# A change to a kernel

A Trainium2 kernel in raw Bass. Each change is traced through the code before it is run; then its result is given, and at the end why.

## The inputs

From the reference program:

~~~python
D_MODEL = 1024
BATCH = 1
SEQ = 512
DEPTH = 1
D_MIX = D_MODEL
CONV_CH = D_MIX // 2
CONV_GROUPS = 8
CONV_K = 3
ATT_HEADS = 8
ATT_W = D_MIX - CONV_CH
HEAD_DIM = ATT_W // ATT_HEADS
Q_BLOCK = 128
PROJ_COLS = 3 * CONV_CH + 3 * ATT_W + ATT_HEADS
PEER_HEADS = 8
N_KEYS = 128
N_EXPERTS = N_KEYS * N_KEYS
PEER_TOPK = 16
D_KEY = 256
TOKEN_CHUNK = 128
EPS = 1e-6
kernel_name = "hymba_conv_fox_peer_adaln_block"
_drawn_inputs = setup_inputs
def setup_inputs(seed: int = 0) -> dict:
    key = jax.random.key(seed)
    ks = jax.random.split(key, 17)
    nrm = jax.random.normal
    f32 = jnp.float32
    return {
        "x": nrm(ks[0], (BATCH, SEQ, D_MODEL), f32),
        "c": nrm(ks[1], (BATCH, D_MODEL), f32),
        "w_ada": nrm(ks[2], (DEPTH, D_MODEL, 6 * D_MODEL), f32) * (0.5 * D_MODEL ** -0.5),
        "b_ada": 0.01 * nrm(ks[3], (DEPTH, 6 * D_MODEL), f32),
        "norm1_g": 1.0 + 0.02 * nrm(ks[4], (DEPTH, D_MODEL), f32),
        "w_in": nrm(ks[5], (DEPTH, D_MODEL, PROJ_COLS), f32) * D_MODEL ** -0.5,
        "b_fgate": jax.random.uniform(ks[6], (DEPTH, ATT_HEADS), f32, 1.0, 4.0),
        "conv_w": nrm(ks[7], (DEPTH, CONV_K, CONV_CH), f32) * CONV_K ** -0.5,
        "q_norm_g": 1.0 + 0.02 * nrm(ks[8], (DEPTH, HEAD_DIM), f32),
        "k_norm_g": 1.0 + 0.02 * nrm(ks[9], (DEPTH, HEAD_DIM), f32),
        "w_out": nrm(ks[10], (DEPTH, D_MIX, D_MODEL), f32) * D_MIX ** -0.5,
        "norm2_g": 1.0 + 0.02 * nrm(ks[11], (DEPTH, D_MODEL), f32),
        "w_peer_q": nrm(ks[12], (DEPTH, D_MODEL, PEER_HEADS * D_KEY), f32) * D_MODEL ** -0.5,
        "sub_keys_1": nrm(ks[13], (DEPTH, N_KEYS, D_KEY // 2), f32) * (D_KEY // 2) ** -0.5,
        "sub_keys_2": nrm(ks[14], (DEPTH, N_KEYS, D_KEY // 2), f32) * (D_KEY // 2) ** -0.5,
        "expert_u": nrm(ks[15], (DEPTH, N_EXPERTS, D_MODEL), f32) * D_MODEL ** -0.5,
        "expert_v": nrm(ks[16], (DEPTH, N_EXPERTS, D_MODEL), f32) * 0.5,
    }
def setup_inputs(seed=0):
    import zlib
    import numpy as np
    out = dict(_drawn_inputs(seed))
    spreads = {}
    factors = {'b_ada': 3.659,
     'norm1_g': 4.715,
     'q_norm_g': 64.0,
     'k_norm_g': 64.0,
     'norm2_g': 39.632,
     'b_fgate': 16.799}
    for name, (base, spread) in spreads.items():
        noise = np.random.default_rng([zlib.crc32(name.encode()), seed]).standard_normal(out[name].shape)
        drawn = base * np.exp(spread * noise) if base else spread * noise
        out[name] = __import__('jax').numpy.asarray(drawn.astype(out[name].dtype))
    for name, factor in factors.items():
        out[name] = (out[name] * factor).astype(out[name].dtype)
    return out
~~~

## The kernel

This version passes the check below. Parts that the changes do not touch are left out, as marked.

~~~python
from contextlib import ExitStack
import concourse.bass as bass
from concourse import mybir
F32 = mybir.dt.float32
F32R = mybir.dt.float32r
BF16 = mybir.dt.bfloat16
U32 = mybir.dt.uint32
ALU = mybir.AluOpType
ACT = mybir.ActivationFunctionType
AX = mybir.AxisListType
P = 128
D = 1024
T = 512
DK = D // P
TT = T // P
HEADS = 8
HD = 64
CT = 4
TOPK = 16
NK = 128
# ... lines 21 to 24 left out
RING = 4
LINE = 1024
AREA = 107 * 1024 + 256
C_V, C_Q, C_CONV, C_OUT, C_PEER, C_U, C_E = 0, 4, 12, 24, 32, 48, 176
# ... lines 29 to 41 left out
POOL_LO = 4
U_A2, U_B, U_C = 36, 44, 116
BODY_CHUNKS = 12
BODY_GROUPS = 8
# ... lines 46 to 55 stand in the diff
            return ctx.enter_context(nc.sbuf_tensor(name, shape, dt))
        def sem(name):
            return ctx.enter_context(nc.semaphore(name))
        mod = sb("mod", [P, ADA], F32)
# ... lines 60 to 77 left out
        sm = sb("sm", [P, SM_N], F32)
        silu = sb("silu", [P, 3, DK], F32)
        gqs = sb("gqs", [P, 1], F32)
# ... lines 81 to 83 left out
        def at(name, kib, shape, dt):
            n = 4 if dt != BF16 else 2
            for d in shape[1:]:
                n *= d
            assert area + kib * 1024 + n <= area + AREA, (name, area, kib, n)
            return nc.alloc_sbuf_tensor_at(name, shape, dt, offset=int(area + kib * 1024))
# ... lines 90 to 94 left out
        fz = at("fz", 56, [HEADS, 6, T], F32)
        qsq_hi = at("qsq_hi", 8, [P, 2, T], F32R)
        qsq_lo = at("qsq_lo", 12, [P, 2, T], F32R)
# ... lines 98 to 116 stand in the diff
        hraw = at("hraw", 97.25, [P, 2, T], F32)
        hfull = at("hfull", 101.25, [P, 2, T], F32)
        sq2 = at("sq2", 56, [P, 2, T], F32)
# ... lines 120 to 165 left out
        ps = ctx.enter_context(nc.psum_tensor("ps", [P, 8, 512], F32))
        tok = ps[:, 5, 0:4 * TAKE_GROUPS * TOK_GROUP].rearrange("p (m n) -> p m n", m=4)
        raw_loaded = [sem(f"raw_loaded{s}") for s in range(RING)]
        hi_ready = sem("hi_ready")
        lo_ready = sem("lo_ready")
# ... lines 171 to 175 left out
        consts = sem("consts")
# ... lines 177 to 180 left out
        ada1_done = sem("ada1_done")
# ... lines 182 to 192 left out
        ahi_ready = sem("ahi_ready")
# ... lines 194 to 197 left out
        wfg_lo_ready = sem("wfg_lo_ready")
        v_taken = sem("v_taken")
        fg_done = sem("fg_done")
# ... lines 201 to 208 stand in the diff
        head_ones_ready = sem("head_ones_ready")
# ... lines 210 to 217 stand in the diff
        exp_ready = sem("exp_ready")
        probs_ready = sem("probs_ready")
        pt_done = sem("pt_done")
# ... lines 221 to 261 left out
        QK_BANKS = (0, 1, 2, 7)
        def sh(part, k):
            return mod[:, part * DK + k:part * DK + k + 1]
        before, twice = 2, (2, 5)
# ... lines 266 to 293 left out
        def _(sp):
            def load(c, slot, lo_before):
                if lo_before is not None:
                    sp.wait_ge(lo_ready, lo_before)
                sp.dma_start(raw[:, slot, :], w_front[c]).then_inc(raw_loaded[slot], 16)
            def load_values(e, s):
                if isinstance(e, int) and e + 3 < POOL_LO:
                    sp.wait_ge(lo_ready, C_E + e + 4)
                else:
                    sp.wait_ge(value_lo_ready, e + (4 - POOL_LO))
                slot = (s + 3) % RING
                sp.dma_start(raw[:, slot, :], w_front[C_E + 7 + e]).then_inc(raw_loaded[slot], 16)
            def load_front(c):
                load(c, c % RING, c - RING + 1 if c >= RING else None)
            sp.dma_start(sm[:, :], small).then_inc(small_in, 16)
            sp.dma_start(xt[:, :, :], x_t).then_inc(x_in, 16)
            def ada_rows(k, part):
                return w_ada[k * P:(k + 1) * P, part * D:(part + 1) * D]
            for half in range(2):
                for k in range(DK):
                    rows = w_ada[k * P:(k + 1) * P, 0:2 * D].rearrange("p (s c) -> p s c", s=2)
                    sp.dma_start(ada1[:, half * DK + k, :].rearrange("p (s c) -> p s c", s=2),
# ... lines 316 to 319 left out
                    load_front(0)
                    load_front(1)
            load_front(3)
# ... lines 323 to 330 stand in the diff
                    sp.wait_ge(ada2_used, a - ADA_RING + 1)
                sp.dma_start(ada2[:, a % ADA_RING, :], ada_rows(a % DK, LATE_PARTS[a // DK]))\
# ... lines 333 to 338 stand in the diff
                    load_front(C_CONV + n + RING)
                for a in tiles[ADA_RING:]:
                    ada_load(a)
# ... lines 342 to 347 left out
            def u_step(e, q, s):
                load(C_U + 7 + e, (s + 3) % RING, C_U + 4 + e)
                sp.wait_ge(gelu_done, e + 3)
                sp.dma_start(gelu_dram[e], gout[:, s, :]).then_inc(gelu_stored[s], 16)
            def gate_store(b, buf):
                sp.wait_ge(scat_added, 8 * b + 10)
                sp.dma_start(gate_dram.rearrange("g p b n -> b p g n")[b],
                             gblock[:, buf, :].rearrange("p (g n) -> p g n", n=GROUP * TOK_BLOCK))\
                  .then_inc(gate_stored[buf], 16)
            with sp.Fori(0, U_B // RING) as i:
                for s in range(RING):
                    u_step(i * RING + s, i, s)
            with sp.Fori(0, (U_C - U_B) // BODY_CHUNKS) as i:
# ... lines 361 to 365 left out
            def gin_load(e, s):
                sp.dma_start(gin[:, s, :], gelu_dram[e][:, 0:DENSE]).then_inc(gin_in[s], 16)
            def gate_load(g, buf):
                sp.dma_start(gates[:, buf, :, :], gate_dram[g]).then_inc(gate_in[buf], 16)
            for b in range(2):
                sp.wait_ge(gate_stored[b], 16 * (DENSE // TOK_BLOCK // 2 + 1))
            for b in range(2):
                gate_load(b, b)
            for s in range(RING):
                sp.wait_ge(gelu_stored[s], 32)
# ... lines 376 to 378 left out
            for s in range(RING):
                sp.wait_ge(gelu_stored[s], 16 * (NK // RING + 1))
            def next_gin(e, s):
                sp.wait_ge(prod_ready, e + 3)
                gin_load(e + RING + 2, (s + 2) % RING)
            def v_step(e, s, gin=True, chunk=True, group=None):
                if group is not None:
                    sp.wait_ge(prod_ready, e + GROUP)
# ... lines 387 to 391 left out
            for e in range(2):
                sp.wait_ge(prod_ready, e + 1)
# ... lines 394 to 396 left out
            with sp.Fori(1, NK // 8 - 1) as i:
# ... lines 398 to 401 left out
            for j in range(DK):
                sp.wait_ge(out_ready, j + 1)
                sp.dma_start(out_t[j * P:(j + 1) * P, :], xt[:, j, :]).then_inc(stored, 16)
            sp.wait_ge(stored, 16 * DK)
        @block.gpsimd
        def _(pool):
            g = nc.gpsimd
            g.memset(ones[:, :], 1.0).then_inc(consts, 1)
            g.memset(ident[:, :], 0.0).then_inc(consts, 1)
            g.memset(identb[:, :], 0.0).then_inc(consts, 1)
            g.memset(head_ones[:, :], 0.0).then_inc(consts, 1)
            g.memset(maskb[:, :], 0.0).then_inc(consts, 1)
            g.memset(zbuf[:, 0:2], 0.0).then_inc(consts, 1)
            g.iota(iota_key[:, :], [[1, NK]], base=0, channel_multiplier=0,
                   allow_small_or_imprecise_dtypes=True).then_inc(consts, 1)
            g.iota(iota_slot[:, :], [[1, TOPK]], base=0, channel_multiplier=0,
                   allow_small_or_imprecise_dtypes=True).then_inc(consts, 1)
            pool.wait_ge(consts, 8)
            g.affine_select(out=ident[:, :], in_=ident[:, :], compare_op=ALU.not_equal, fill=1.0, base=0,
                            pattern=[[-1, P]], channel_multiplier=1).then_inc(consts, 1)
            g.affine_select(out=identb[:, :], in_=identb[:, :], compare_op=ALU.not_equal, fill=1.0, base=0,
                            pattern=[[-1, P]], channel_multiplier=1).then_inc(consts, 1)
            g.affine_select(out=maskb[:, :], in_=maskb[:, :], compare_op=ALU.is_ge, fill=MASKED, base=0,
                            pattern=[[-1, P]], channel_multiplier=1).then_inc(consts, 1)
            for b in range(P // HD):
                part = slice(b * HD, (b + 1) * HD)
                pool.wait_ge(consts, 11 + b)
                g.memset(head_ones[part, part], 1.0).then_inc(consts, 1)
            def lo_part(c, s):
# ... lines 431 to 443 stand in the diff
            for c in range(RING):
                lo_part(c, c)
                if c < DK // 4:
                    for k in (2 * c, 2 * c + 1):
# ... lines 448 to 454 stand in the diff
                if n >= ROWS:
                    pool.wait_ge(row_added, n - ROWS + 1)
                g.indirect_dma_start(rows[:, n % ROWS, :], None, w_front.rearrange("c p n -> (c p) n"),
# ... lines 458 to 462 left out
            for e in range(POOL_LO):
                lo_part(C_E + e, e)
# ... lines 465 to 482 left out
        def _(act):
            a = nc.scalar
            def split(c, slot, loads, used):
# ... lines 486 to 488 left out
                a.activation(whi[:, slot, :], raw[:, slot, :], ACT.Copy).then_inc(hi_ready, 1)
# ... lines 490 to 498 left out
            a.activation(silu[:, 0, :], sm[:, SM_C:SM_C + DK], ACT.Exp, scale=-1.0).then_inc(exp_c, 1)
# ... lines 500 to 504 left out
            def modulated_hi(n, k, part):
                act.wait_ge(hraw_ready, n * DK + k + 1)
                if n == 0 and k < DK // 2:
# ... lines 508 to 512 left out
                    a.activation(ahi[:, k, :], hfull[:, k % 2, :], ACT.Copy).then_inc(ahi_ready, 1)
                    return
                a.activation(ahi[:, k, :], (hraw, hraw2)[n][:, k % 2, :], ACT.Identity, bias=sh(part, k)).then_inc(ahi_ready, 1)
# ... lines 516 to 530 left out
            a.activation(wfg_hi[:, :], wfg[:, :], ACT.Copy).then_inc(wfg_hi_ready, 1)
            act.wait_ge(consts, 13)
            a.activation(head_ones_r[:, :], head_ones[:, :], ACT.Copy).then_inc(head_ones_ready, 1)
            for c in range(C_V + 1, C_Q):
                split_front(c + 3)
            act.wait_ge(chunk_used, C_Q)
            for t in range(TT):
                a.activation(vt[:, t, :], ps[:, t, :], ACT.Copy).then_inc(v_taken, 1)
# ... lines 539 to 542 left out
            def head_root(i):
                act.wait_ge(qss_ready, i + 1)
                if i >= 2:
                    act.wait_ge(qk_ready, i - 1)
                a.activation(std[:, i % 2, :], ps[:, 3 + i % 2, :], ACT.Sqrt, bias=eps[:, :], scale=1.0 / HD)\
                 .then_inc(qstd_ready, 1)
            for i in range(2 * CT):
                split_front(C_Q + i + 3)
                act.wait_ge(chunk_used, C_Q + i + 1)
                if i >= 2:
                    act.wait_ge(qsq_lo_ready, i - 1)
                a.activation(sq[:, i % 2, :], ps[:, QK_BANKS[i % 4], :], ACT.Square).then_inc(qsq_ready, 1)
                if i >= 2:
                    act.wait_ge(qss_ready, i - 1)
                act.wait_ge(qsq_ready, i + 1)
# ... lines 558 to 569 stand in the diff
                if n % 3 == 0:
                    if i >= 1:
                        act.wait_ge(z_ready, i)
                    a.activation(cgate[:, :], ps[:, conv_bank(n), :], ACT.Copy).then_inc(cgate_ready, 1)
                elif n % 3 == 2:
                    act.wait_ge(yconv_ready, i + 1)
                    a.activation(yhi[:, i, :], yconv[:, :], ACT.Copy).then_inc(yconv_hi, 1)
            split_front(C_CONV + 3)
            head_root(2 * CT - 1)
# ... lines 579 to 588 stand in the diff
                        if h >= 2:
                            act.wait_ge(pv_done, h - 1)
                        a.activation(probs_t[k][:, :], ps[:, 4 + k % 2, k * P:T], ACT.Copy).then_inc(pt_taken, 1)
                if h < HEADS:
                    act.wait_ge(max_ready, h + 1)
                    for q in range(TT):
                        pr = probs[h % 2][q]
                        a.activation(pr[:, :], pr[:, :], ACT.Exp, bias=stat[:, h % 2, 1, q:q + 1],
# ... lines 597 to 604 stand in the diff
                if h >= 2 and h % 2 == 0:
                    act.wait_ge(pv_done, h)
                    a.activation(yhi[:, CT + h // 2 - 1, :], ps[:, 6, :], ACT.Copy).then_inc(att_hi, 1)
# ... lines 608 to 616 left out
            def scores_take(c):
# ... lines 618 to 620 left out
                a.activation(scores[:, c % SCORE_RING, :], ps[:, 2 + c % 2, :], ACT.Copy).then_inc(scores_taken, 1)
            for c in range(2 * PH):
# ... lines 623 to 626 left out
                a.activation(pq[:, c % 2, :], ps[:, c % 2, :], ACT.Copy).then_inc(pq_taken, 1)
# ... lines 628 to 635 left out
            with act.Fori(0, U_A2 // RING) as i:
# ... lines 637 to 640 left out
            for e in range(U_A2, U_B):
                u_step(e, e // RING, e % RING)
                if e == U_A2 + 1:
                    act.wait_ge(slots_done, 1)
                    a.activation(gate_hi[:, 0:DENSE], ps[:, 2, 0:DENSE], ACT.Copy).then_inc(gate_hi_ready, 1)
            def take_scatter(g, s):
                for half in range(2):
                    act.wait_ge(scat_done, g * 2 + (half + 5))
                    a.activation(group_gates(s, half), group_sums(0, half), ACT.Copy).then_inc(scat_hi_taken, 1)
            with act.Fori(0, (U_C - U_B) // BODY_CHUNKS) as i:
# ... lines 651 to 656 left out
            with act.Fori(U_C // RING, NK // RING - 1) as i:
                for s in range(RING):
                    u_step(i * RING + s, i, s)
            def prod_hi(e, s, used):
                act.wait_ge(prod_ready, e + 1)
                if used:
                    act.wait_ge(chunk_used, e + (C_E - RING + 1))
                a.activation(phi[:, s % RING, :], prod[:, s % 2, :], ACT.Copy).then_inc(phi_ready, 1)
# ... lines 665 to 680 left out
        def _(dve):
# ... lines 682 to 689 left out
            v.tensor_tensor(silu[:, 0, :], sm[:, SM_C:SM_C + DK], silu[:, 2, :], ALU.mult).then_inc(silu_ready, 1)
# ... lines 691 to 700 left out
            def make_hraw(n, k):
                if n == 0 and 2 <= k < DK // 2 + 2:
                    dve.wait_ge(ahi_ready, k - 1)
                elif k >= 2:
                    dve.wait_ge(*lo_parts(n, k - 2))
                v.scalar_tensor_tensor((hraw, hraw2)[n][:, k % 2, :], xt[:, k, :], gs[:, n, k:k + 1],
                                       (rstd, rstd2)[n][:, :],
                                       ALU.mult, ALU.mult).then_inc(hraw_ready, 1)
            def make_alo(n, k, part):
                dve.wait_ge(ahi_ready, n * DK + k + 1)
                v.scalar_tensor_tensor(alo[:, k, :], (hraw, hraw2)[n][:, k % 2, :], sh(part, k),
                                       ahi[:, k, :].bitcast(F32),
                                       ALU.add, ALU.subtract).then_inc(alo_ready, 1)
# ... lines 714 to 726 left out
            def take_mod(n, done, bank=7):
                first = LATE_PARTS[n] * DK
                dve.wait_ge(adasum_done, done)
                v.tensor_tensor(mod[:, first:first + DK], ps[:, bank, first:first + DK],
                                sm[:, SM_BADA + first:SM_BADA + first + DK], ALU.add).then_inc(mod_ready, 1)
# ... lines 732 to 736 left out
            def first_mod(half):
                def columns(x):
                    return x.rearrange("p (s k) -> p s k", s=2)[:, :, half * DK // 2:(half + 1) * DK // 2]
                dve.wait_ge(ada1_done, half + 1)
                v.tensor_tensor(columns(mod[:, 0:2 * DK]), columns(ps[:, 7, 0:2 * DK]),
                                columns(sm[:, SM_BADA:SM_BADA + 2 * DK]), ALU.add).then_inc(mod_ready, 1)
                dve.drain()
                k0 = half * DK // 2
                v.scalar_tensor_tensor(gs[:, 0, k0:k0 + DK // 2], mod[:, DK + k0:DK + k0 + DK // 2], 1.0,
                                       sm[:, SM_G1 + k0:SM_G1 + k0 + DK // 2], ALU.add, ALU.mult)
# ... lines 747 to 759 left out
            v.tensor_tensor(wfg_lo[:, :], wfg[:, :], wfg_hi[:, :].bitcast(F32), ALU.subtract).then_inc(wfg_lo_ready, 1)
            dve.wait_ge(fg_done, 1)
            v.tensor_scalar(fz[:, 0, :], ps[0:HEADS, 5, :], sm[0:HEADS, SM_BF:SM_BF + 1], None, ALU.add)
            dve.drain()
            v.tensor_scalar(fz[:, 1, :], fz[:, 0, :], -1.0, None, ALU.mult)
# ... lines 765 to 768 left out
            v.tensor_tensor(fz[:, 0, :], fz[:, 4, :], fz[:, 5, :], ALU.subtract)
            v.memset(fz[:, 1, :], 1.0)
            dve.drain()
            v.tensor_tensor_scan(neg_f[:, :], fz[:, 1, :], fz[:, 0, :], 0.0, ALU.mult, ALU.add)\
             .then_inc(neg_f_ready, 1)
            def head_squares_lo(i):
# ... lines 775 to 777 left out
                v.tensor_tensor(qsq_lo[:, i % 2, :], sq[:, i % 2, :], qsq_hi[:, i % 2, :].bitcast(F32), ALU.subtract)\
                 .then_inc(qsq_lo_ready, 1)
            def head_normed(i):
                dve.drain()
# ... lines 782 to 800 stand in the diff
                if n % 3 == 1:
                    dve.wait_ge(cgate_ready, i + 1)
                    dve.wait_ge(chunk_used, C_CONV + n + 1)
                    v.tensor_tensor(zbuf[:, 2:T + 2], ps[:, conv_bank(n), :], cgate[:, :], ALU.mult).then_inc(z_ready, 1)
                    dve.drain()
                    w = [sm[:, SM_CW + 3 * i + k:SM_CW + 3 * i + k + 1] for k in range(3)]
                    v.tensor_scalar(taps[:, :], zbuf[:, 0:T], w[0], None, ALU.mult)
                    for k in (1, 2):
                        dve.drain()
                        v.scalar_tensor_tensor(taps[:, :], zbuf[:, k:T + k], w[k], taps[:, :], ALU.mult, ALU.add)
                    dve.drain()
                elif n % 3 == 2:
                    dve.wait_ge(chunk_used, C_CONV + n + 1)
                    v.tensor_tensor(yconv[:, :], ps[:, conv_bank(n), :], taps[:, :], ALU.mult).then_inc(yconv_ready, 1)
            def conv_lo(n):
                i = n // 3
                if n % 3 == 2:
                    dve.wait_ge(yconv_hi, i + 1)
                    v.tensor_tensor(ylo[:, i, :], yconv[:, :], yhi[:, i, :].bitcast(F32), ALU.subtract)\
# ... lines 820 to 827 left out
            def heads_lo(pair):
                k = CT + pair
                dve.wait_ge(att_hi, pair + 1)
                v.tensor_tensor(ylo[:, k, :], ps[:, 6, :], yhi[:, k, :].bitcast(F32), ALU.subtract)\
                 .then_inc(att_lo, 1)
# ... lines 833 to 845 stand in the diff
                    v.tensor_scalar(stat[:, b, 1, :], stat[:, b, 0, :], -1.0, None, ALU.mult).then_inc(max_ready, 1)
                if h >= 3 and h % 2 == 1:
                    heads_lo(h // 2 - 1)
                for n in chunks_to_take(h):
                    conv_part(n)
                if h < HEADS:
# ... lines 852 to 854 left out
                    for q in range(TT):
                        last = v.tensor_scalar(probs[b][q][:, :], probs[b][q][:, :], stat[:, b, 3, q:q + 1], None,
                                               ALU.mult)
                    last.then_inc(probs_ready, 1)
                for n in chunks_to_take(h):
                    conv_lo(n)
                if h < HEADS:
                    ada_late(head_tiles(h))
            heads_lo(CT - 1)
# ... lines 864 to 866 left out
            v.scalar_tensor_tensor(gs[:, 1, :], mod[:, 4 * DK:5 * DK], 1.0, sm[:, SM_G2:SM_G2 + DK],
                                   ALU.add, ALU.mult)
            for j in range(DK):
                dve.wait_ge(chunk_used, C_OUT + j + 1)
                v.scalar_tensor_tensor(xt[:, j, :], ps[:, j % 2, :], sh(2, j), xt[:, j, :], ALU.mult, ALU.add)\
# ... lines 872 to 880 left out
            def rank_scores(c):
# ... lines 882 to 895 left out
                for t in range(TT):
                    last = v.max_index(top_i[:, t, c, 8:16], top_v[:, t, c, 8:16], rest[t])
                last.then_inc(scores_ranked, 1)
# ... lines 899 to 901 left out
            v.tensor_copy(slot_of[:, :, :], iota_slot[:, :].unsqueeze(2).to_broadcast([P, TOPK, PH * TOPK]))
# ... lines 903 to 956 left out
            v.tensor_tensor(grouped, grouped, esum[:, 1, :].unsqueeze(2).to_broadcast([P, TT * PH, TOPK]),
                            ALU.mult).then_inc(gates_ready, 1)
# ... lines 959 to 983 left out
            def make_onehots(g, s):
# ... lines 985 to 994 left out
                v.tensor_tensor(o[:, :, 2 * NK:3 * NK], same, lo, ALU.mult).then_inc(onehot_ready, 1)
# ... lines 996 to 1014 left out
            def make_prod(e, q, s):
# ... lines 1016 to 1019 left out
                v.tensor_tensor(prod[:, s % 2, :].rearrange("p (b t) -> p b t", t=TOK_BLOCK),
                                gin[:, s % RING, :].rearrange("p (b t) -> p b t", t=TOK_BLOCK),
                                gates[:, s // GROUP, :, t0:t0 + TOK_BLOCK], ALU.mult).then_inc(prod_ready, 1)
# ... lines 1023 to 1025 left out
            def prod_lo(e, s):
                dve.wait_ge(phi_ready, e + 1)
                v.tensor_tensor(plo[:, s % RING, :], prod[:, s % 2, :], phi[:, s % RING, :].bitcast(F32),
                                ALU.subtract).then_inc(plo_ready, 1)
# ... lines 1030 to 1034 left out
            def add_row(n):
# ... lines 1036 to 1039 left out
                if n == 0:
                    v.tensor_scalar(acc[:, :], row, factor, None, ALU.mult).then_inc(row_added, 1)
                else:
                    v.scalar_tensor_tensor(acc[:, :], row, factor, acc[:, :], ALU.mult, ALU.add).then_inc(row_added, 1)
            def value_lo(e):
                dve.wait_ge(hi_ready, C_E + e + 1)
                v.tensor_tensor(wlo[:, e % RING, :], raw[:, e % RING, :], whi[:, e % RING, :].bitcast(F32),
                                ALU.subtract).then_inc(value_lo_ready, 1)
# ... lines 1048 to 1069 left out
        def _(pe):
            mm = nc.tensor.matmul
            pe.sem_inc(scat_done, 4)
            def column(k):
                return slice(k * P, (k + 1) * P)
            def product(out, pairs):
                for n, ((shi, slo), (mhi, mlo)) in enumerate(pairs):
                    mm(out, shi, mhi, start=n == 0, stop=False)
                    mm(out, shi, mlo, start=False, stop=False)
                    last = mm(out, slo, mhi, start=False, stop=n == len(pairs) - 1)
# ... lines 1080 to 1082 left out
            def project(c, out, hi, lo):
                pe.wait_ge(lo_ready, c + 1)
                product(out, [(weights(c % RING, k), (hi[:, k, :], lo[:, k, :])) for k in range(DK)])\
                    .then_inc(chunk_used, 1)
            def project_as_ready(chunks, outs, hi, lo, waits):
                for n, (k, hi_wait, lo_wait) in enumerate(waits):
                    def lo_product(c, out):
                        last = mm(out, weights(c % RING, k)[0], lo[:, k, :], start=False, stop=n == DK - 1)
                        if n == DK - 1:
                            last.then_inc(chunk_used, 1)
                    pe.wait_ge(*(lo_wait if n else hi_wait))
                    for c, out in zip(chunks, outs):
                        if n == 0:
                            pe.wait_ge(lo_ready, c + 1)
# ... lines 1097 to 1105 left out
            def modulation(total, first, bank=7):
                for k in range(total.shape[-1] // P):
                    n = first + k
                    last = mm(ps[:, bank, n:n + 1], total[:, column(k)], ones[:, 0:1], start=True, stop=True)
# ... lines 1110 to 1113 left out
            def first_modulation(half):
# ... lines 1115 to 1119 left out
                for part in range(2):
                    for m in range(DK // 2):
                        n = part * DK + half * DK // 2 + m
                        out = ps[:, 7, n:n + 1]
                        for k in rest:
                            at_k = slice((part * DK // 2 + m) * P, (part * DK // 2 + m + 1) * P)
                            mm(out, ada1[:, half * DK + k, at_k], silu[:, 0, k:k + 1], start=k == rest[0], stop=False)
                        last = mm(out, adasum1[:, half, part, column(m)], ones[:, 0:1], start=len(rest) == 0, stop=True)
                last.then_inc(ada1_done, 1)
            pe.wait_ge(consts, 13)
            for k in range(DK):
                pe.wait_ge(sq_ready, k + 1)
                last = mm(ps[:, 6, :], ones[:, :], sq[:, k % 2, :], start=k == 0, stop=k == DK - 1)
                last.then_inc(sq_summed, 1)
# ... lines 1134 to 1136 left out
            for c in range(C_V, C_Q):
                pe.wait_ge(lo_ready, c + 1)
                for half in range(2):
                    k = 2 * (c - C_V) + half
                    wh, wl = (w[:, c % RING, half * T:(half + 1) * T] for w in (whi, wlo))
                    pe.wait_ge(ahi_ready, k + 1)
                    for t in range(TT):
                        mm(ps[:, t, :], ahi[:, k, column(t)], wh, start=k == 0, stop=False)
                        mm(ps[:, t, :], ahi[:, k, column(t)], wl, start=False, stop=False)
# ... lines 1146 to 1148 left out
                    for t in range(TT):
                        last = mm(ps[:, t, :], alo[:, k, column(t)], wh, start=False, stop=k == DK - 1)
                last.then_inc(chunk_used, 1)
            pe.wait_ge(wfg_lo_ready, 1)
            product(ps[:, 5, :], [((wfg_hi[:, column(k)], wfg_lo[:, column(k)]), (ahi[:, k, :], alo[:, k, :]))
                                  for k in range(DK)]).then_inc(fg_done, 1)
            def head_squares(i):
                pe.wait_ge(qsq_lo_ready, i + 1)
                out = ps[:, 3 + i % 2, :]
                mm(out, head_ones_r[:, :], qsq_hi[:, i % 2, :], start=True, stop=False)
                mm(out, head_ones_r[:, :], qsq_lo[:, i % 2, :], start=False, stop=True).then_inc(qss_ready, 1)
            for i in range(2 * CT):
                if i < 3:
                    pe.wait_ge(v_taken, i + 1)
                elif i >= 4:
                    pe.wait_ge(qk_ready, i - 3)
                project(C_Q + i, ps[:, QK_BANKS[i % 4], :], ahi, alo)
                if i == 1:
                    pe.wait_ge(v_taken, TT)
# ... lines 1168 to 1185 stand in the diff
                pe.wait_ge(probs_ready, h + 1)
                if 4 * h + k >= 2:
                    pe.wait_ge(pt_taken, 4 * h + k - 1)
                for q in range(k, TT):
                    last = nc.tensor.transpose(ps[:, 4 + k % 2, column(q)], probs[h % 2][q][:, column(k)], ident[:, :])
                last.then_inc(pt_done, 1)
            def weighted_values(h):
                half = slice(h % 2 * HD, (h % 2 + 1) * HD)
# ... lines 1194 to 1196 left out
                for k in range(TT):
                    last = mm(ps[half, 6, k * P:T], vt[:, k, h * HD:(h + 1) * HD], probs_t[k][:, :],
                              start=k == 0, stop=k == TT - 1)
                last.then_inc(pv_done, 1)
            def conv_chunk(n):
                if n >= before + 2:
                    pe.wait_ge(*conv_taken(n - 2))
                project(C_CONV + n, ps[:, conv_bank(n), :], ahi, alo)
# ... lines 1205 to 1214 stand in the diff
                    if h < HEADS:
                        logits(h, 2 * pair)
                        logits(h, 2 * pair + 1)
# ... lines 1218 to 1221 left out
                        probs_transposed(h - 1, 2 * pair)
                        probs_transposed(h - 1, 2 * pair + 1)
                if h in (3, 6):
# ... lines 1225 to 1232 stand in the diff
                    for n in step_chunks(h)[1:]:
                        conv_chunk(n)
            project_as_ready([C_OUT], [ps[:, 0, :]], yhi, ylo,
                             [(CT + k, (att_hi, k + 1), (att_lo, k + 1)) for k in range(CT - 1)]
                             + [(k, (yconv_hi, k + 1), (yconv_lo, k + 1)) for k in range(CT)]
                             + [(DK - 1, (att_hi, CT), (att_lo, CT))])
# ... lines 1239 to 1245 left out
            mm(ps[:, 2, :], ones[:, :], sqsum[:, :], start=True, stop=False)
            pe.wait_ge(sq_ready, 2 * DK)
            mm(ps[:, 2, :], ones[:, :], sq2[:, (DK - 1) % 2, :], start=False, stop=True).then_inc(ss_ready, 1)
            late_modulation(2, bank=6)
            def key_scores(c):
# ... lines 1251 to 1253 left out
                for t in range(TT):
                    last = mm(ps[:, 2 + c % 2, column(t)], pq[:, c % 2, column(t)], keys[:, c % 2, :],
                              start=True, stop=True)
                last.then_inc(scores_done, 1)
            pe.wait_ge(keys_in, 16)
            project_as_ready([C_PEER, C_PEER + 1], [ps[:, 0, :], ps[:, 1, :]], ahi, alo,
                             [(k, (ahi_ready, DK + k + 1), lo_parts(1, k)) for k in range(DK)])
# ... lines 1261 to 1267 left out
            def u_tile(e, s):
                pe.wait_ge(gelu_done, e + 1)
                pe.wait_ge(lo_ready, e + (C_U + 1))
                product(ps[:, 6 + s % 2, :], [(weights(s % RING, k), (ahi[:, k, :], alo[:, k, :])) for k in range(DK)])\
                    .then_inc(chunk_used, 1)
            def scatter(g, s):
                pe.wait_ge(onehot_ready, g + 1)
                for k in range(TOK_GROUP):
# ... lines 1276 to 1278 left out
                    last = mm(ps[:, k // 2, k % 2 * 2 * NK:(k % 2 + 1) * 2 * NK], o[:, 0:NK], o[:, NK:3 * NK],
                              start=True, stop=True)
                    if k % 4 == 3:
                        last.then_inc(scat_done, 1)
            with pe.Fori(0, U_A2 // RING) as i:
                for s in range(RING):
                    u_tile(i * RING + s, s)
            for e in range(U_A2, U_B):
                u_tile(e, e)
                if e == U_A2:
                    pe.wait_ge(gates_ready, 1)
                    for k in range(3):
                        for t in range(FETCHED):
                            last = nc.tensor.transpose(ps[:, k, column(t)], picked[:, k, column(t)], ident[:, :])
                    last.then_inc(slots_done, 1)
# ... lines 1294 to 1302 left out
            def v_tile(e, s, first=False, final=False):
                pe.wait_ge(plo_ready, e + 1)
                if isinstance(e, int) and e < POOL_LO:
                    pe.wait_ge(lo_ready, C_E + e + 1)
# ... lines 1307 to 1309 left out
                for j in range(DK):
# ... lines 1311 to 1316 left out
                    last = mm(out, wl, phi[:, slot, :], start=False, stop=final)
                    if final:
                        pe.wait_ge(row_added, NK)
                        nc.tensor.transpose(ps[:, j, DENSE:T], acc[:, column(j)], ident[:, :]).then_inc(out_done, 1)
                if not final:
                    last.then_inc(chunk_used, 1)
# ... lines 1323 to 1340 left out
    half = CT * P
# ... lines 1342 to 1369 left out
~~~

## The check

Each version is built for the chip and then run in the instruction-level simulator with its race detector on. The run must end, and the outputs must be finite and agree with the reference within bounds. A version can fail by a data race, a semaphore race, a deadlock, NaN or inf, wrong values, a read of memory that it has not written, or a refusal by the build. The simulator fills memory that was never written with NaN and refuses most reads of bytes that still belong to an earlier tile. The race detector takes semaphore waits and drains, with what follows from them, as order. Queue order serves between TensorE's matmuls and transposes, except in the row-tile case below; on another engine it does not order a compute instruction's write after an earlier compute instruction's read, whatever the distance. It also counts as data races, when nothing orders them, two engines on one PSUM bank and 32-partition quadrant, reads included; two matmuls from different row tiles of one tiling mode into one bank and quadrant; and two Pool instructions in which different Q7 cores both read or both write the same 16 partitions, the cores being counted from each operand's start partition. A wait on an engine's compute instruction covers its earlier compute instructions. Most reads of SBUF or PSUM bytes last written under another tensor's name are refused, padding included.

## Change 1, to the kernel above

~~~diff
--- before.py
+++ after.py
@@ -46,10 +46,12 @@
 GROUPS = DENSE // TOK_GROUP
 TAKE_GROUPS = 8
 SCORE_RING = 3
+DECAY_RING = 4
 SM_C, SM_BADA, SM_G1, SM_G2, SM_CW, SM_GQ, SM_GK, SM_BF = 0, 8, 56, 64, 72, 84, 85, 86
 SM_N = SM_BF + 1
 def build(nc, x_t, small, w_fg, sub_keys, w_ada, w_front, out_t):
     gelu_dram = nc.dram_tensor("gelu_spill", (NK, P, T), F32).ap()
+    decay_dram = nc.dram_tensor("decay_rows", (HEADS, T), F32).ap()
     gate_dram = nc.dram_tensor("gate_spill", (NK // GROUP, P, DENSE // TOK_BLOCK, GROUP * TOK_BLOCK), F32).ap()
     with ExitStack() as ctx:
         def sb(name, shape, dt):
@@ -98,19 +100,15 @@
         head_ones_r = at("head_ones_r", 16, [P, P], F32R)
         yhi = at("yhi", 0, [P, DK, T], F32R)
         ylo = at("ylo", 16, [P, DK, T], F32R)
-        qn = at("qn", 32, [P, CT, T], F32)
+        q_of = [at(f"q_of{h}", (32, 34, 36, 38, 81.25, 101.25, 103.25, 105.25)[h], [P, T], F32) for h in range(HEADS)]
         kn = at("kn", 40, [P, CT, T], F32)
         vt = at("vt", 48, [P, TT, T], F32)
         probs = [[at(f"probs{b}_{q}", 56 + 5 * b + q * (q + 1) / 4, [P, (q + 1) * P], F32) for q in range(TT)]
                  for b in range(2)]
         probs_t = [at(f"probs_t{k}", 66 + (0, 2, 3.5, 4.5)[k], [P, T - k * P], F32) for k in range(TT)]
-        decay = at("decay", 71, [P, 2, T], F32)
-        pick = at("pick", 75, [HEADS, HEADS * P], F32)
+        decay = at("decay", 71, [P, DECAY_RING, T], F32)
         zbuf = at("zbuf", 79, [P, T + 2], F32)
         neg_f = at("neg_f", 68, [HEADS, T], F32)
-        neg_hi = at("neg_hi", 81.25, [HEADS, T], F32R)
-        neg_lo = at("neg_lo", 101.25, [HEADS, T], F32R)
-        pick_r = at("pick_r", 103.25, [HEADS, HEADS * P], F32R)
         sq = at("sq", 85.25, [P, 2, T], F32)
         std = at("std", 91.25, [P, 2, T], F32)
         rstd = at("rstd", 95.25, [P, T], F32)
@@ -201,8 +199,7 @@
         fg_neg = sem("fg_neg")
         fg_ln = sem("fg_ln")
         neg_f_ready = sem("neg_f_ready")
-        neg_hi_ready = sem("neg_hi_ready")
-        neg_lo_ready = sem("neg_lo_ready")
+        zeros_ready = sem("zeros_ready")
         qsq_ready = sem("qsq_ready")
         qsq_hi_ready = sem("qsq_hi_ready")
         qsq_lo_ready = sem("qsq_lo_ready")
@@ -210,8 +207,8 @@
         qss_ready = sem("qss_ready")
         qstd_ready = sem("qstd_ready")
         qk_ready = sem("qk_ready")
-        decay_done = sem("decay_done")
-        decay_ready = sem("decay_ready")
+        decay_stored = sem("decay_stored")
+        decay_in = [sem(f"decay_in{d}") for d in range(DECAY_RING)]
         logits_done = sem("logits_done")
         logits_taken = sem("logits_taken")
         max_ready = sem("max_ready")
@@ -323,8 +320,19 @@
             sp.wait_ge(ada1_summed, 2)
             sp.dma_start(wfg[:, :], w_fg).then_inc(wfg_in, 16)
             sp.dma_start(keys[:, :, :], sub_keys).then_inc(keys_in, 16)
+            def decay_load(h):
+                d = h % DECAY_RING
+                if h >= DECAY_RING:
+                    sp.wait_ge(logits_taken, 4 * (h - DECAY_RING + 1))
+                sp.dma_start(decay[:, d, :], decay_dram[h:h + 1, :].to_broadcast([P, T])).then_inc(decay_in[d], 16)
             for c in range(RING, C_CONV + before + RING):
                 load_front(c)
+                if c == C_Q + RING + 4:
+                    sp.wait_ge(neg_f_ready, 1)
+                    sp.dma_start(decay_dram, neg_f[:, :]).then_inc(decay_stored, 16)
+            sp.wait_ge(decay_stored, 16)
+            for h in range(DECAY_RING):
+                decay_load(h)
             sp.wait_ge(qk_ready, 2 * CT)
             def ada_load(a):
                 if a >= ADA_RING:
@@ -333,6 +341,8 @@
                   .then_inc(ada2_in[a % ADA_RING], 16)
             for h in range(HEADS):
                 tiles = head_tiles(h)
+                if 1 <= h <= HEADS - DECAY_RING:
+                    decay_load(h + DECAY_RING - 1)
                 for a in tiles[:ADA_RING]:
                     ada_load(a)
                 for n in step_chunks(h):
@@ -431,13 +441,7 @@
                 pool.wait_ge(hi_ready, c + 1)
                 g.tensor_tensor(wlo[:, s, :], raw[:, s, :], whi[:, s, :].bitcast(F32), ALU.subtract)\
                  .then_inc(lo_ready, 1)
-            g.memset(pick[:, :], 0.0).then_inc(consts, 1)
-            pool.wait_ge(consts, 14)
-            g.affine_select(out=pick[:, :].rearrange("p (h m) -> p h m", m=P),
-                            in_=pick[:, :].rearrange("p (h m) -> p h m", m=P),
-                            compare_op=ALU.not_equal, fill=1.0, base=0,
-                            pattern=[[-1, HEADS], [0, P]], channel_multiplier=1).then_inc(consts, 1)
-            pool.wait_ge(consts, 15)
+            pool.wait_ge(consts, 13)
             g.iota(token[:, :], [[0, 1]], base=FETCHED * P, channel_multiplier=1,
                    allow_small_or_imprecise_dtypes=True).then_inc(token_ready, 1)
             pool.wait_ge(token_ready, 1)
@@ -448,7 +452,18 @@
                         pool.wait_ge(ahi_ready, k + 1)
                         g.tensor_tensor(alo[:, k, :], hfull[:, k % 2, :], ahi[:, k, :].bitcast(F32), ALU.subtract)\
                          .then_inc(alo_first_ready, 1)
-            with pool.Fori(1, C_E // RING) as i:
+            for c in range(RING, 2 * RING):
+                lo_part(c, c % RING)
+            pool.wait_ge(ada1_done, 2)
+            pool.wait_ge(ahi_ready, DK // 2)
+            pool.wait_ge(lo_ready, 2 * RING)
+            for h in range(HEADS):
+                other = slice((1 - h % 2) * HD, (2 - h % 2) * HD)
+                if h >= 1:
+                    pool.wait_ge(zeros_ready, h)
+                g.memset(q_of[h][other, :], 0.0).then_inc(zeros_ready, 1)
+            pool.wait_ge(zeros_ready, HEADS)
+            with pool.Fori(2, C_E // RING) as i:
                 for s in range(RING):
                     lo_part(i * RING + s, s)
             def fetch_row(n):
@@ -558,12 +573,6 @@
                 a.activation(qsq_hi[:, i % 2, :], sq[:, i % 2, :], ACT.Copy).then_inc(qsq_hi_ready, 1)
                 if i >= 1:
                     head_root(i - 1)
-                if i == 1:
-                    act.wait_ge(neg_f_ready, 1)
-                    a.activation(neg_hi[:, :], neg_f[:, :], ACT.Copy).then_inc(neg_hi_ready, 1)
-            def decay_take(h):
-                act.wait_ge(decay_done, h + 1)
-                a.activation(decay[:, h % 2, :], ps[:, 3, :], ACT.Copy).then_inc(decay_ready, 1)
             def conv_part(n):
                 act.wait_ge(chunk_used, C_CONV + n + 1)
                 i = n // 3
@@ -579,10 +588,11 @@
             act.wait_ge(qk_ready, 2 * CT)
             conv_part(0)
             split_front(C_CONV + 4)
-            decay_take(0)
             for h in range(HEADS + 1):
                 if h < HEADS:
                     split_front(C_CONV + step_chunks(h)[0] + 3)
+                if h == 1:
+                    act.wait_ge(decay_stored, 16)
                 if h >= 1:
                     for k in range(TT):
                         act.wait_ge(pt_done, 4 * (h - 1) + k + 1)
@@ -597,8 +607,6 @@
                                      accum_out=stat[:, h % 2, 2, q:q + 1]).then_inc(exp_ready, 1)
                 for n in chunks_to_take(h):
                     conv_part(n)
-                if h + 1 < HEADS:
-                    decay_take(h + 1)
                 if h < HEADS:
                     for n in step_chunks(h)[1:]:
                         split_front(C_CONV + n + 3)
@@ -782,19 +790,19 @@
                 dve.wait_ge(qstd_ready, i + 1)
                 v.reciprocal(rstd[:, :], std[:, i % 2, :])
                 dve.drain()
-                dst, g1 = (qn, gqs[:, :]) if i < CT else (kn, sm[:, SM_GK:SM_GK + 1])
-                v.scalar_tensor_tensor(dst[:, i % CT, :], ps[:, QK_BANKS[i % 4], :], g1, rstd[:, :],
-                                       ALU.mult, ALU.mult).then_inc(qk_ready, 1)
+                if i >= CT:
+                    v.scalar_tensor_tensor(kn[:, i % CT, :], ps[:, QK_BANKS[i % 4], :], sm[:, SM_GK:SM_GK + 1], rstd[:, :],
+                                           ALU.mult, ALU.mult).then_inc(qk_ready, 1)
+                    return
+                for b in range(2):
+                    own = slice(b * HD, (b + 1) * HD)
+                    last = v.scalar_tensor_tensor(q_of[2 * i + b][own, :], ps[own, QK_BANKS[i % 4], :], gqs[own, :],
+                                                  rstd[own, :], ALU.mult, ALU.mult)
+                last.then_inc(qk_ready, 1)
             for i in range(2 * CT):
                 head_squares_lo(i)
                 if i >= 1:
                     head_normed(i - 1)
-                if i == 3:
-                    dve.wait_ge(consts, 15)
-                    v.tensor_copy(pick_r[:, :], pick[:, :])
-                    dve.wait_ge(neg_hi_ready, 1)
-                    v.tensor_tensor(neg_lo[:, :], neg_f[:, :], neg_hi[:, :].bitcast(F32), ALU.subtract)\
-                     .then_inc(neg_lo_ready, 1)
             head_normed(2 * CT - 1)
             def conv_part(n):
                 i = n // 3
@@ -833,13 +841,13 @@
             for h in range(HEADS + 1):
                 b = h % 2
                 if h < HEADS:
-                    dve.wait_ge(decay_ready, h + 1)
+                    dve.wait_ge(decay_in[h % DECAY_RING], 16 * (h // DECAY_RING + 1))
                     if h >= 2:
                         dve.wait_ge(pt_done, 4 * (h - 1))
                     for q in range(TT):
                         n = (q + 1) * P
                         dve.wait_ge(logits_done, 4 * h + q + 1)
-                        v.tensor_tensor_reduce(out=probs[b][q][:, :], in0=ps[:, 2 + q % 2, 0:n], in1=decay[:, b, 0:n],
+                        v.tensor_tensor_reduce(out=probs[b][q][:, :], in0=ps[:, 2 + q % 2, 0:n], in1=decay[:, h % DECAY_RING, 0:n],
                                                scale=1.0, scalar=LOWEST, op0=ALU.add, op1=ALU.max,
                                                accum_out=stat[:, b, 0, q:q + 1]).then_inc(logits_taken, 1)
                     dve.drain()
@@ -1168,18 +1176,11 @@
                     pe.wait_ge(head_ones_ready, 1)
                 if i >= 1:
                     head_squares(i - 1)
-            def decay_row(h):
-                if h >= 1:
-                    pe.wait_ge(logits_taken, 4 * h)
-                mm(ps[:, 3, :], pick_r[:, column(h)], neg_hi[:, :], start=True, stop=False)
-                mm(ps[:, 3, :], pick_r[:, column(h)], neg_lo[:, :], start=False, stop=True).then_inc(decay_done, 1)
             def logits(h, q):
-                n, half = (q + 1) * P, slice(h % 2 * HD, (h % 2 + 1) * HD)
+                n = (q + 1) * P
                 if 4 * h + q >= 2:
                     pe.wait_ge(logits_taken, 4 * h + q - 1)
-                if q == 1:
-                    pe.wait_ge(decay_ready, h + 1)
-                mm(ps[:, 2 + q % 2, 0:n], qn[half, h // 2, column(q)], kn[half, h // 2, 0:n], start=True, stop=False)
+                mm(ps[:, 2 + q % 2, 0:n], q_of[h][:, column(q)], kn[:, h // 2, 0:n], start=True, stop=False)
                 mm(ps[:, 2 + q % 2, column(q)], identb[:, :], maskb[:, :], start=False, stop=True)\
                     .then_inc(logits_done, 1)
             def probs_transposed(h, k):
@@ -1205,10 +1206,9 @@
             pe.wait_ge(neg_f_ready, 1)
             conv_chunk(0)
             head_squares(2 * CT - 1)
-            pe.wait_ge(neg_lo_ready, 1)
             pe.wait_ge(qk_ready, 2 * CT - 1)
-            decay_row(0)
             conv_chunk(1)
+            pe.wait_ge(zeros_ready, HEADS)
             pe.wait_ge(qk_ready, 2 * CT)
             for h in range(HEADS + 1):
                 for pair in range(2):
@@ -1225,8 +1225,6 @@
                     late_modulation(h // 3 - 1)
                 if h < HEADS:
                     conv_chunk(step_chunks(h)[0])
-                if h + 1 < HEADS:
-                    decay_row(h + 1)
                 if h >= 1:
                     weighted_values(h - 1)
                 if h < HEADS:
~~~

### Trace

1. Hunks in order.
- `DECAY_RING = 4`; new DRAM `decay_dram` (8, 512).
- `qn` becomes eight `q_of` tiles of 2 KiB. `decay` grows to four slots. `pick`, `neg_hi`, `neg_lo`, `pick_r` go.
- Semaphores: `zeros_ready`, `decay_stored`, `decay_in[4]` replace `neg_hi_ready`, `neg_lo_ready`, `decay_done`, `decay_ready`.
- SP: store of `neg_f`, broadcast loads into `decay`, four refills inside the head loop.
- Pool: `pick` removed, `consts` wait 13, chunks 4..7 unrolled, eight half-tile memsets, Fori from 2.
- ACT: `neg_hi` and `decay_take` removed; wait on `decay_stored` at h == 1.
- DVE: q written as two 64-partition halves; `pick_r`/`neg_lo` removed; `decay` indexed modulo 4.
- PE: `decay_row` removed; `logits` contracts over 128 partitions; wait `zeros_ready` 8.

2. Layout in KiB. `q_of0..3` fill 32..40, the old `qn`, up to `kn` at 40. `decay` is 4 × 2 = 8, so 71..79, ending at `zbuf`. `zbuf` is 514 × 4 = 2056 bytes and ends near 81.01. `q_of4` is 81.25..83.25, exactly the old `neg_hi`. `q_of5` to `q_of7` are 101.25..107.25, the old `neg_lo` plus `pick_r`. The limit AREA is 107 × 1024 + 256 = 109824 bytes; 105.25 × 1024 + 2048 = 109824. The `at` assertion uses `<=`, so it holds with equality.

3. Do the early memsets hit live bytes? `hfull` occupies 101.25..105.25, under `q_of5` and `q_of6`. ACT reads it for k = 0..3 and posts `ahi_ready`; Pool waits `ahi_ready` 4. Pool itself reads it for the four `alo` tiles, in trips c = 0 and 1 of its first loop, and later waits its own `lo_ready` 8. That wait is on a later Pool instruction and covers them. `ada1` is last read by DVE's summing and `adasum1` by `first_modulation(1)`, which posts the second `ada1_done`; Pool waits 2. The summing that precedes that product is ordered through it, provided the hidden wait at PE's start is there, which `adasum1` being its operand requires.

4. Is `wfg` under an early memset? The placements of `wfg`, `wfg_hi`, `wfg_lo` are left out. Pool's `lo_ready` 8 needs `hi_ready` 8, the split of chunk 7 in ACT's first query trip, after `act.wait_ge(chunk_used, C_Q)`. That orders the V products; that it orders `fg_done` the printed lines do not show. If nothing hidden orders it, an overlap with 32..40 would race. `vt` at 48..56 and `head_ones_r` at 16 are written before `fg_done`, so those places are excluded for `wfg`, but 32..40 is not. This stays open, and the printed lines show no overlap.

5. Pool against itself. The memsets alternate partitions 64..127 and 0..63. Cores are counted from the operand's start partition, so different cores could touch the same 16 partitions. Before memset h there is `pool.wait_ge(zeros_ready, h)`; before the first, `lo_ready` 8; after the last, `zeros_ready` 8. Every neighbour pair is ordered. `consts`: 8 + 3 + 2 = 13, so the new wait of 13 is met. No printed wait asks for 14 or 15 any longer.

6. Unrolled `lo_part(c, c % RING)` for 4..7 gives slots 0..3, and Fori(2, 44) starts at chunk 8. No chunk is skipped or repeated. The `wlo` slot is free when `hi_ready` c+1 arrives, if `split` waits for the old chunk as its `used` argument suggests; this is unchanged by the edit.

7. DVE query write. For i = 0: b = 0 writes `q_of[0][0:64]`, b = 1 writes `q_of[1][64:128]`. Pool zeroes `other`: for h = 0 it is 64..128, for h = 1 it is 0..64. The halves are disjoint and complete. Operands of one instruction start together at 0 or at 64, with one PSUM input, so quadrants agree. The increment sits on the second instruction and covers the first. `rstd` is rewritten only after the drain opening the next `head_normed`. The own halves of `q_of5` and `q_of6` over `hfull` are written at i = 2, 3, after PE has consumed the V operands made from `hfull`.

8. PE operands. `q_of[h][:, column(q)]` is [128, 128] and `kn[:, h//2, 0:n]` is [128, n]. For h = 5 the lower half is zero, the upper half is head 5's query, and `kn` upper half at index 2 is head 5's key. The zero half times finite `kn` adds 0. The values equal the old 64-row product. Every byte was written under the `q_of` name: `zeros_ready` 8 and `qk_ready` 8 stand before the first logits. All rows are now used, so no row tiles arise.

9. PSUM banks. Bank 3 was last filled by `head_squares(6)` and read by `head_root(6)`; `qk_ready` 8 implies that read. Bank 2 held query/key chunk 6, read before `qk_ready` 7. In the loop, logits (h, 1) waits `logits_taken` 4h, which is (h-1, 3), the last reader of bank 3. Logits (h, 0) waits 4h-1, which is (h-1, 2) on bank 2. Removing `decay_row` leaves no uncovered write. `conv_chunk(1)` keeps the `qk_ready` 7 wait; its bank function is left out.

10. DRAM round trip. At c = 12, within range(4, 18), SP loads chunk 12, waits `neg_f_ready` 1 and stores 8 × 512 floats. Then `decay_stored` 16 precedes the loads. The Trainium skill's DMA page says that only the full completion count orders a dependent DMA; both sides use it. The broadcast repeats only the source, which that page allows. Each `decay_in[d]` carries one load at a time: 16 for h < 4, 32 for h ≥ 4, matching `16 * (h // DECAY_RING + 1)`.

11. Who held 71..79 before? The loads follow `load_front(17)`, which waits `lo_ready` 14. That needs `zeros_ready` 8, hence `ada1_done` 2, and chunk 13's split, hence the fg product passed on PE. Early tenants are finished.

12. `neg_f` at 68..70 lies under `probs_t1` (68..69.5) and `probs_t2` (69.5..70.5). ACT is the first to write there, at h = 1, after `act.wait_ge(decay_stored, 16)`. The store's read is ordered. `probs_t0` at 66..68 is clear of it.

13. Deadlock at SP? The `neg_f` wait depends on fg, ACT's exp and ln and DVE's scan, none needing chunk 13. At h = 1 `decay_load(4)` waits `logits_taken` 4, head 0's four reductions. At h = 3 it waits 12, head 2. DVE reaches head 2 after head 1's conv and `ada_late`, whose loads SP issued by its trip 1. At h = 4 it waits 16, head 3, supplied the same way. Four chunks are loaded ahead. No cycle. Refill of slot 0 follows all four reads of head 0.

14. Removed ACT waits on `decay_done`: the surviving ACT work names its own producers, `pt_done`, `pv_done`, `max_ready`, `chunk_used`. DVE's write of `probs[b]` still waits `pt_done` 4(h-1). Nothing printed leaned on the removed chain.

15. Weighing: every printed dependency closes. The riskiest new access is the Pool memset of `q_of` over early tenants, closed by `ada1_done` 2, `ahi_ready` 4 and `lo_ready` 8; only the hidden `wfg` placement leaves a possible data race. The forecast is a pass.

Verdict before the run: it passes the check (chance of passing: 75 in 100).

### Result

The version passed the check. It also gave the right result on a Trainium2 chip.

## Why change 1 passed

A near version failed with a data race:

~~~text
RaceCondition: Serialization hazard (Pool instruction with Q7 core 4 writing SBUF partitions 64-79 then Pool instruction with Q7 core 0 writing SBUF partitions 64-79): the earlier instruction is Pool instruction #31 and engine Pool is only synchronized with Pool instructions through #27 when the current instruction issues; two Q7 cores both reading, or both writing, the same 16 SBUF partitions at the same time can corrupt data and hang the Pool engine (seen on trn2 hardware). Make the Pool engine wait for the earlier instruction's completion before it issues the current one.
Earlier instruction:
[cut]
~~~

From that version to this one:

~~~diff
--- before.py
+++ after.py
@@ -457,4 +457,5 @@
             pool.wait_ge(ada1_done, 2)
             pool.wait_ge(ahi_ready, DK // 2)
+            pool.wait_ge(lo_ready, 2 * RING)
             for h in range(HEADS):
                 other = slice((1 - h % 2) * HD, (2 - h % 2) * HD)
~~~

The fragile place is the join between full-width Pool work and the first half-width memset. `lo_part` writes `wlo[:, s, :]` from partition 0, so core 4 writes partitions 64 to 79. For h = 0, `other` is 64 to 127 and `g.memset(q_of[h][other, :], 0.0)` starts at partition 64, so core 0 writes 64 to 79.

The near version lacks only `pool.wait_ge(lo_ready, 2 * RING)`. Its waits on `ada1_done` and `ahi_ready` do not say that `lo_part(7)` has finished. The message reports exactly core 4 then core 0 on 64-79, with Pool synchronized only through #27 while #31 is the earlier instruction. The cut message does not name the lines; #31 is likely `lo_part(7)`, the last Pool instruction before the memset.

Eight increments of `lo_ready`, one per chunk 0 to 7, close it. At the far end, the last memset that starts at partition 64 is h = 6, and `pool.wait_ge(zeros_ready, h)` before h = 7 already covers it. The h = 7 memset starts at partition 0, so its cores pair with the same partitions as those of `lo_part`, and `pool.wait_ge(zeros_ready, HEADS)` is not what keeps this hazard away from chunk 8; removing that wait is not run.

The deciding rule is in the message: two Q7 cores must not both write the same 16 partitions unless Pool has waited for the earlier instruction. The GPSIMD page adds that consecutive Pool instructions are no barrier between the cores.

The trace in hindsight. The forecast was right. Step 5 decided it: it names `lo_ready` 8 before the first memset and `zeros_ready` 8 after the last, though it names no core pair.



Step 4 left open whether `wfg` lies under an early memset; the pass shows no such race in this version. Step 3 leaned on unseen waits before `first_modulation` and the placement of `ada1` and `adasum1`, step 6 on the body of `split`, step 9 on the bank function, and step 11 on the waits behind chunk 13's split. The pass agrees with all of them.

To carry over. When a Pool instruction on a partition slice that starts above 0 is placed beside full-width Pool instructions, work out which core writes each 16 partitions from each operand's start. Then check, at both ends of the new block, that a Pool wait or an explicit Pool drain covers each neighbour whose cores collide.
